# A change to a kernel

A Trainium2 kernel in raw Bass. Each change is traced through the code before it is run; then its result is given, and at the end why.

## The inputs

From the reference program:

~~~python
D_MODEL = 1024
BATCH = 1
SEQ = 256
DEPTH = 2
HEAD_DIM = 64
ATTN_Q_HEADS = 8
ATTN_KV_HEADS = 2
ATTN_GROUP = ATTN_Q_HEADS // ATTN_KV_HEADS
WINDOW = 128
BLOCK = 128
SPAN = BLOCK + 2 * WINDOW
N_BUCKETS = 32
MAX_DISTANCE = 128
DN_HEADS = 8
DN_DK = 64
DN_DV = 64
DN_CONV = 5
DN_CHUNK = 64
POOL_WINDOWS = (2, 4, 8, 16)
N_POOL_GROUPS = 4
POOL_GROUP = 128
ATTN_W = ATTN_Q_HEADS * HEAD_DIM
KV_W = ATTN_KV_HEADS * HEAD_DIM
DN_QK_W = DN_HEADS * DN_DK
DN_V_W = DN_HEADS * DN_DV
DN_CONV_CH = 2 * DN_QK_W + DN_V_W
POOL_W = N_POOL_GROUPS * POOL_GROUP
BRANCH_W = 512
N_BRANCH = 3
SPLIT_SIZES = (ATTN_W, KV_W, KV_W, DN_QK_W, DN_QK_W, DN_V_W, DN_V_W, 4 * DN_HEADS, POOL_W, N_BRANCH * D_MODEL)
IN_COLS = sum(SPLIT_SIZES)
D_FF = 2816
N_EXPERTS = 8
TOP_K = 2
D_FF_EXPERT = 3584
N_DENSE = (DEPTH + 1) // 2
N_MOE = DEPTH // 2
DEEPNORM_ALPHA = (2.0 * DEPTH) ** 0.25
DEEPNORM_BETA = (8.0 * DEPTH) ** -0.25
LN_EPS = 1e-5
RMS_EPS = 1e-6
NEG_INF = -1e30
f32 = jnp.float32
~~~

The reference program's inputs, by name, type and shape:

~~~text
x: float32 [1, 256, 1024]
w_in: float32 [2, 1024, 6432]
attn_sink: float32 [2, 8]
rel_bias: float32 [32, 8]
conv_w: float32 [2, 5, 1536]
a_log: float32 [2, 2, 8]
dt_bias: float32 [2, 2, 8]
dn_norm_w: float32 [2, 64]
pool_w: float32 [2, 4, 128, 128]
pool_scale: float32 [2, 512]
w_branch: float32 [2, 3, 512, 1024]
w_out: float32 [2, 1024, 1024]
ln1_g: float32 [2, 1024]
ln1_b: float32 [2, 1024]
ln2_g: float32 [2, 1024]
ln2_b: float32 [2, 1024]
ffn_w1: float32 [1, 1024, 2816]
ffn_w3: float32 [1, 1024, 2816]
ffn_w2: float32 [1, 2816, 1024]
router_w: float32 [1, 1024, 8]
moe_wg: float32 [1, 8, 1024, 3584]
moe_wu: float32 [1, 8, 1024, 3584]
moe_wd: float32 [1, 8, 3584, 1024]
~~~

## The kernel

This version passes the check below. Parts that the changes do not touch are left out, as marked.

~~~python
import math
from contextlib import ExitStack
import numpy as np
import concourse.bass as bass
from concourse import mybir
F32 = mybir.dt.float32
F32R = mybir.dt.float32r
I32 = mybir.dt.int32
U32 = mybir.dt.uint32
ALU = mybir.AluOpType
ACT = mybir.ActivationFunctionType
AX = mybir.AxisListType
P = 128
DEPTH = 2
SEQ = 256
NT = SEQ // P
D = 1024
KT = D // P
HD = 64
QH, KVH = 8, 2
DNH = 8
CONV = 5
CHUNK = 64
BR = 512
BT = BR // P
NB = 3
N_BUCKETS = 32
MAX_DISTANCE = 128
WINDOW = 128
STRIP = 3 * P
POOL_WINDOWS = (2, 4, 8, 16)
DFF = 2816
DFFE = 3584
NE = 8
ALPHA = (2.0 * DEPTH) ** 0.25
LN_EPS = 1e-5
NEG = -1e30
LEVELS = 6
C_Q, C_K, C_DQ, C_DK, C_DV, C_Z, C_AB, C_PU, C_G = 0, 512, 768, 1280, 1792, 2304, 2816, 2848, 3360
CAP = 96
TOP_K = 2
MAXP = (SEQ * TOP_K + NE * (CAP - 1)) // CAP
SLOT = 4096
SUB = 1024
HI_BUFS = 4
MIX_SLOTS, DENSE_SLOTS, MOE_SLOTS = 4, 6, 7
SETS = [(0, 0), (1, 1), (0, 1), (1, 0)]
HEAD_AT = [2 * (w % 4) + w // 4 for w in range(DNH)]
CONST = {}
# ... lines 50 to 69 left out
def pool_table():
    t = np.arange(SEQ)
    out = np.zeros((SEQ, len(POOL_WINDOWS), SEQ), np.float32)
    for g, w in enumerate(POOL_WINDOWS):
        r = w // 2
        count = (np.minimum(t + r, SEQ - 1) - np.maximum(t - r, 0) + 1).astype(np.float32)
        out[:, g, :] = (np.abs(t[:, None] - t[None, :]) <= r) / count[None, :] - np.eye(SEQ)
    return np.ascontiguousarray(out.reshape(NT, P, len(POOL_WINDOWS), SEQ).transpose(1, 0, 2, 3))
def bucket_table():
    rel = np.arange(-255, 257)
    nb = N_BUCKETS // 2
    max_exact = nb // 2
    n = np.abs(rel)
    large = max_exact + (np.log(np.maximum(n, 1) / max_exact) / np.log(MAX_DISTANCE / max_exact)
                         * (nb - max_exact)).astype(np.int32)
    large = np.minimum(large, nb - 1)
    bucket = np.where(rel > 0, nb, 0) + np.where(n < max_exact, n, large)
    hot = (np.arange(N_BUCKETS)[:, None] == bucket[None, :]).astype(np.float32)
    mask = np.where(n <= WINDOW, 0.0, NEG).astype(np.float32)
    return hot, np.ascontiguousarray(np.broadcast_to(mask, (QH, 512)))
class Ring:
    def __init__(self):
        self.slot, self.full, self.before, self.last = {}, {}, {}, {}
        self.count = [0] * MOE_SLOTS
    def add(self, name, slot, loads=1):
        self.slot[name] = slot
        self.count[slot] += 16 * loads
        self.full[name] = self.count[slot]
        self.before[name] = self.last.get(slot)
        self.last[slot] = name
GATE_ORDER = (2, 0, 1)
def mixer_ring():
    r = Ring()
    names = ["dk", "dq", "dv", "kvab", "q", "z", "pu", "pool"]
    for n in GATE_ORDER:
        names += [f"gate{n}0", f"gate{n}1", f"branch{n}"]
    names += ["out0", "out1"]
    for k, name in enumerate(names):
        r.add(name, k % MIX_SLOTS, {"kvab": 2, "branch0": 2}.get(name, 1))
    return r
def build(nc, A, out):
    es = ExitStack()
    with es:
        def sb(name, n, dt=F32, p=P):
            return es.enter_context(nc.sbuf_tensor(name, [p, n], dt))
        def sem(name):
            return es.enter_context(nc.semaphore(name))
        at = {}
        def sb_at(name, n):
            t = sb(name, n)
            at[name] = nc.sbuf_base - 4 * n
            return t
# ... lines 122 to 125 left out
        M = sb_at("M", 24064)
# ... lines 127 to 138 left out
        ps = [es.enter_context(nc.psum_tensor(f"ps{i}", [P, 512], F32)) for i in range(8)]
        def C(name):
            a, b = CONST[name]
            return cst[:, a:b]
# ... lines 143 to 145 left out
        hT = hT_mem[:, :].rearrange("p (k s) -> p k s", k=KT)
        strip = strip_mem[:, :].rearrange("p (h c) -> p h c", h=QH)
        ab = ab_mem[:, :].rearrange("p (t c) -> p t c", t=NT)
        def m(at, n, k=None):
            v = M[:, at:at + n]
            return v if k is None else v.rearrange("p (k n) -> p k n", k=k)
        def r_view(name, under, start, n):
            return nc.alloc_sbuf_tensor_at(name, [P, n], F32R, offset=at[under] + 4 * start)
        oAT = m(0, 1024, BT)
# ... lines 155 to 161 left out
        S = m(8192, 1024).rearrange("p (d k n) -> p d k n", d=2, k=4)
# ... lines 163 to 173 left out
        AT = m(W0 + 1024, 1024, DNH)
        XT = m(W0 + 2048, 1024, DNH)
        X = m(W0 + 3072, 1024, DNH)
        AL = m(W0 + 4096, 1024, DNH)
# ... lines 178 to 188 left out
        PT = m(18944, 1024, 2)
# ... lines 190 to 194 left out
        gtmp = m(10240, 1024, 2)
        mT = m(0, 2048, KT)
        lng = m(2048, 1024)
        lnb = m(3072, 1024)
        sg = m(4096, 512, 2)
        aT = m(4608, 1024, 4)
        acc = m(4096, 2048, NT)
        disp = m(6144, 192, NT)
        comb = m(6336, 192, NT)
        combT = m(6528, 256, NT)
        y = m(6784, 1024)
        sge = m(7808, 1024, 2)
        ae = m(8832, 1024, 2)
# ... lines 208 to 218 left out
        router = m(10600, KT * NE, KT)
        def carve(mem, at=0):
            at = [at]
            def take(n, k=None):
                v = mem[:, at[0]:at[0] + n]
                at[0] += n
                return v if k is None else v.rearrange("p (k n) -> p k n", k=k)
            return take
# ... lines 227 to 243 left out
        cnt, nch, end, sbase = take(8), take(8), take(8), take(8)
# ... lines 245 to 248 left out
        idf = take(MAXP)
        def slot(s):
            return ring_mem[:, s * SLOT:(s + 1) * SLOT] if s < MIX_SLOTS else m(11776 + (s - MIX_SLOTS) * SLOT, SLOT)
        def w_lo(s):
            return lo_ring[:, s * SLOT:(s + 1) * SLOT] if s < MIX_SLOTS else lo_extra[:, (s - MIX_SLOTS) * SLOT:(s - MIX_SLOTS + 1) * SLOT]
        ring = mixer_ring()
        dense = mixer_ring()
        used = {"dk": ("p1_mm", 4), "dq": ("p1_mm", 8), "dv": ("p1_mm", 12), "kvab": ("p1_mm", 17), "q": ("p1_mm", 21),
                "z": ("p1_mm", 23), "pu": ("p1_mm", 25), "pool": ("pool_mm", 1)}
        for a, n in enumerate(GATE_ORDER):
            used[f"gate{n}0"], used[f"gate{n}1"] = ("gate_mm", 4 * a + 2), ("gate_mm", 4 * a + 4)
            used[f"branch{n}"] = ("up_mm", 4 * a + 4)
        used["out0"], used["out1"] = ("out_mm", 2), ("out_mm", 4)
        FB = [(f, min(512, DFF - f)) for f in range(0, DFF, 512)]
        for b in range(len(FB)):
            for j, w in enumerate("guw"):
                dense.add(f"{w}{b}", (3 * b + j) % DENSE_SLOTS)
                used[f"{w}{b}"] = ("dn_mm" if w == "w" else "upf_mm", (FB[b][0] + FB[b][1]) // P)
        NFB = DFFE // 512
        moe = mixer_ring()
        PASS_ORDER = ["g0", "u0"] + [f"{w}{b + (w != 'w')}" for b in range(NFB - 1) for w in "guw"] + [f"w{NFB - 1}"]
        for k, name in enumerate(PASS_ORDER):
            moe.add(name, k % MOE_SLOTS)
        PARTS = SLOT // SUB
        SUBS = PARTS * len(PASS_ORDER)
        last_part = {name: PARTS * k + PARTS - 1 for k, name in enumerate(PASS_ORDER)}
        PASS_CHUNKS = 3 * NFB
        PASS_ROUNDS = PASS_CHUNKS // MOE_SLOTS
        assert PASS_CHUNKS % MOE_SLOTS == 0
        def after_part(n, product, turned_a, combine, tokens):
            lead = HI_BUFS - 1
            for b in range(NFB):
                if n == last_part[f"u{b}"] + lead:
                    product(b)
                if n == (last_part[f"g{b + 1}"] if b < NFB - 1 else last_part[f"u{b}"] + 1) + lead:
                    turned_a(b)
            if n == last_part["g1"] + lead:
                combine()
            if n == last_part[f"u{NFB - 1}"] + lead:
                tokens()
# ... lines 289 to 299 left out
        N_PARAMS = 5
        cleared, by_name = [], {}
        def lsem(name):
            cleared.append(sem(name))
            by_name[name] = cleared[-1]
            return cleared[-1]
        full = [lsem(f"full{s}") for s in range(MOE_SLOTS)]
        tr_mm, tr_a, tr_d = lsem("tr_mm"), lsem("tr_a"), lsem("tr_d")
# ... lines 308 to 323 left out
        s_zero, ws_mm, vn_done, st_mm, sc_done, s_done, o_ev = (lsem(n) for n in ("s_zero", "ws_mm", "vn_done", "st_mm", "sc_done", "s_done", "o_ev"))
        zn_done, osq_done, or_v, or_a, od_done, ot_mm, ot_ev = (lsem(n) for n in ("zn_done", "osq_done", "or_v", "or_a", "od_done", "ot_mm", "ot_ev"))
        gate_mm, gate_ev, up_mm, up_ev, mrg = lsem("gate_mm"), lsem("gate_ev"), lsem("up_mm"), lsem("up_ev"), lsem("mrg")
        mt_mm, mt_a, mt_d, out_mm = lsem("mt_mm"), lsem("mt_a"), lsem("mt_d"), lsem("out_mm")
        res1, lnv, lna = lsem("res1"), lsem("lnv"), lsem("lna")
        ln1_done = lsem("ln1_done")
        upf_mm, sg_ev, af_ev, dn_mm = lsem("upf_mm"), lsem("sg_ev"), lsem("af_ev"), lsem("dn_mm")
        res2, ln2_half, layer_done, arrived = (lsem(n) for n in ("res2", "ln2_half", "layer_done", "arrived"))
        rl_mm, rl_v, rl_a, rc_mm, ids_done = (lsem(n) for n in ("rl_mm", "rl_v", "rl_a", "rc_mm", "ids_done"))
        dispv, xg_mm, xgh_ev, xgl_ev = (lsem(n) for n in ("dispv", "xg_mm", "xgh_ev", "xgl_ev"))
        part_hi, part_lo, part_mm = lsem("part_hi"), lsem("part_lo"), lsem("part_mm")
        at_mm, ath_ev, atl_ev = lsem("at_mm"), lsem("ath_ev"), lsem("atl_ev")
        ct_mm, ct_ev, ya_ev, yd_ev, cb_mm, acc_add = (lsem(n) for n in ("ct_mm", "ct_ev", "ya_ev", "yd_ev", "cb_mm", "acc_add"))
        N_P1 = 25
        block = es.enter_context(nc.Block())
        @block.sync
        def _(sp):
            sp.dma_start(cst[:, :], A["consts"]).then_inc(consts_in, 16)
            sp.dma_start(h, A["x"][0].rearrange("(t p) d -> p t d", p=P)).then_inc(x_in, 16)
            with sp.Fori(0, DEPTH) as l:
# ... lines 344 to 346 left out
                def wait_used(name):
                    which, value = used[name]
                    sp.wait_ge(by_name[which], value)
                def put(name, src, at=0):
                    s = ring.slot[name]
                    if ring.before[name] and at == 0:
                        wait_used(ring.before[name])
                    n = src.shape[1] * src.shape[2]
                    dst = slot(s)[:, at:at + n].rearrange("p (k n) -> p k n", k=src.shape[1])
                    sp.dma_start(dst, src).then_inc(full[s], 16)
                put("dk", w_in[:, :, C_DK:C_DK + 512])
                put("dq", w_in[:, :, C_DQ:C_DQ + 512])
# ... lines 359 to 365 left out
                for n in GATE_ORDER:
# ... lines 367 to 370 left out
                    if n == 0:
# ... lines 372 to 375 left out
                        for e in range(2):
                            sp.dma_start(dst[HD * e:HD * e + HD], src[e]).then_inc(full[s], 16)
                    else:
                        put(f"branch{n}", wb.rearrange("(t p) n -> p t n", p=P))
                for hf in range(2):
                    put(f"out{hf}", w_out[:, :, hf * 512:hf * 512 + 512])
                def put_dense(name, src):
                    s = dense.slot[name]
                    if dense.before[name]:
                        wait_used(dense.before[name])
                    elif s == MIX_SLOTS:
                        sp.wait_ge(ot_ev, 2)
                    n = src.shape[1] * src.shape[2]
                    sp.dma_start(slot(s)[:, 0:n].rearrange("p (k n) -> p k n", k=src.shape[1]), src).then_inc(full[s], 16)
                with sp.If(l < 1):
                    g, u, w = A["ffn_w1"][0], A["ffn_w3"][0], A["ffn_w2"][0]
# ... lines 392 to 432 left out
                def row(name, n):
                    return A[name][bass.ds(l, 1)].to_broadcast([P, n])
# ... lines 435 to 457 left out
                    def head(v):
                        return v.rearrange("p (h c) -> p h c", h=DNH)
                    def scale(v):
                        return v.rearrange("p (h c) -> p h c", c=1).to_broadcast([P, DNH, HD])
# ... lines 462 to 537 left out
        def _(pe):
            t = nc.tensor
            def mm(o, a, b, start=True, stop=True, shared=False):
                return t.matmul(o, a, b, start=start, stop=stop, skip_group_check=shared)
            pe.wait_ge(consts_in, 16)
            pe.wait_ge(rel_in, 48)
            mm(ps[0][0:QH, :], M[0:N_BUCKETS, 512:520], M[0:N_BUCKETS, 0:512]).then_inc(rows_mm, 1)
            pe.wait_ge(rows_ev, 1)
            pe.wait_ge(x_in, 16)
            with pe.Fori(0, DEPTH) as l:
                def loaded(r, name):
                    pe.wait_ge(full[r.slot[name]], r.full[name])
                def turn_h(first):
                    for i in range(4):
                        T, kq = i // 2, i % 2
                        for j in range(4):
                            k = 4 * kq + j
                            last = t.transpose(ps[i][:, j * P:j * P + P], h[:, T, k * P:k * P + P], ident)
                        last.then_inc(tr_mm, 1)
                    pe.wait_ge(tr_a, 2 * first + 2)
                    pe.wait_ge(tr_d, 2 * first + 2)
                turn_h(0)
                unit = [0]
                def p1(kind, name, col, ncol, width, T=None):
                    u = unit[0]
                    if u >= 4:
                        pe.wait_ge(p1_ev, u - 3)
                    loaded(ring, name)
                    w = slot(ring.slot[name])[:, col:col + KT * width].rearrange("p (k n) -> p k n", k=KT)
                    o = ps[4 + u % 4]
                    for k in range(KT):
                        if kind == "T":
                            last = mm(o[:, 0:SEQ], w[:, k, ncol:ncol + P], hT[:, k, :], k == 0, k == KT - 1)
                        else:
                            last = mm(o[:, 0:width], hT[:, k, T * P:T * P + P], w[:, k, :], k == 0, k == KT - 1)
                    last.then_inc(p1_mm, 1)
                    unit[0] += 1
# ... lines 575 to 604 left out
                def score(n):
                    e = n % 2
                    if n < 4:
                        pe.wait_ge(rs_done, 2 * n + 1)
                    else:
                        pe.wait_ge(sc_ev, n - 3)
                    for i in (n - e, n - e + 1):
                        Q, tt, r = i // 4, i % 4, HD * e
                        last = mm(ps[n % 4][:, (i % 2) * SEQ:(i % 2) * SEQ + SEQ], qA[r:r + HD, tt, Q * P:Q * P + P], kA[r:r + HD, :])
                    last.then_inc(sc_mm, 1)
# ... lines 615 to 632 left out
                B = slot(ring.slot["pool"])[:, 0:2048].rearrange("p (t g s) -> p t g s", t=NT, g=BT)
                for b in range(2):
                    pe.wait_ge(kv_ev, b + 1)
                    for g2 in range(2):
                        grp = 2 * b + g2
                        for T in range(NT):
                            last = mm(ps[4 + b][:, g2 * SEQ:g2 * SEQ + SEQ], pu[:, T, grp * P:grp * P + P], B[:, T, grp, :],
                                      T == 0, T == NT - 1)
# ... lines 641 to 824 left out
                    w = slot(ring.slot[f"out{hf}"]).rearrange("p (k n) -> p k n", k=KT)
                    for T in range(NT):
                        for k in range(KT):
                            last = mm(ps[4 + 2 * hf + T][:, :], mT[:, k, T * P:T * P + P], w[:, k, :], k == 0, k == KT - 1)
                        last.then_inc(out_mm, 1)
                pe.wait_ge(ln1_done, NT)
                turn_h(1)
                pe.wait_ge(res1, 4)
                with pe.If(l < 1):
                    NF = DFF // P
                    def up(f):
                        b, j = f // 4, f % 4
                        n = FB[b][1]
                        if j == 0:
                            loaded(dense, f"g{b}")
                            loaded(dense, f"u{b}")
                        if f >= 2:
                            pe.wait_ge(af_ev, f - 1)
                        for q, w in enumerate("gu"):
                            wv = slot(dense.slot[f"{w}{b}"])[:, 0:KT * n].rearrange("p (k n) -> p k n", k=KT)
                            for k in range(KT):
                                last = mm(ps[f % 2][:, q * SEQ:q * SEQ + SEQ], wv[:, k, j * P:j * P + P], hT[:, k, :],
                                          k == 0, k == KT - 1)
                        last.then_inc(upf_mm, 1)
                    def down(f):
                        b, j = f // 4, f % 4
                        if j == 0:
                            loaded(dense, f"w{b}")
                        wv = slot(dense.slot[f"w{b}"]).rearrange("p (k n) -> p k n", k=4)
                        pe.wait_ge(af_ev, f + 1)
                        for T in range(NT):
                            for dh in range(2):
                                last = mm(ps[4 + 2 * T + dh][:, :], aT[:, f % 4, T * P:T * P + P],
                                          wv[:, j, dh * 512:dh * 512 + 512], f == 0, f == NF - 1)
                        last.then_inc(dn_mm, 1)
                    up(0)
                    for f in range(1, NF):
                        up(f)
                        down(f - 1)
                    down(NF - 1)
                with pe.Else():
                    pe.wait_ge(router_in, 16)
                    for T in range(NT):
                        for k in range(KT):
                            last = mm(ps[T][:, 0:NE], hT[:, k, T * P:T * P + P], router[:, k, :], k == 0, k == KT - 1)
                        last.then_inc(rl_mm, 1)
                    pe.wait_ge(rl_v, 12)
                    one = scal[:, 3:4].to_broadcast([P, P])
# ... lines 873 to 875 left out
                    mm(ps[2][:, 16:24], one, sel[:, 0, :], True, False)
                    mm(ps[2][:, 16:24], one, sel[:, 1, :], False, True).then_inc(rc_mm, 1)
                    pe.wait_ge(ids_done, 1)
                    pe.sem_inc(part_mm, SUBS)
                    def gather():
                        for k in range(KT):
                            for T in range(NT):
                                last = mm(ps[2 + k // 4][:, (k % 4) * CAP:(k % 4) * CAP + CAP], h[:, T, k * P:k * P + P],
                                          disp[:, T, :], T == 0, T == NT - 1)
                        last.then_inc(xg_mm, 1)
# ... lines 886 to 888 left out
                    with pe.Fori(0, MAXP) as p:
                        with pe.If(p < total):
                            def part(name, s):
                                n = last_part[name] - (PARTS - 1) + s
                                pe.wait_ge(part_lo, p * SUBS + (n + 1))
                                at_hi = (n % HI_BUFS) * SUB
                                return w_hi[:, at_hi:at_hi + SUB], w_lo(moe.slot[name])[:, s * SUB:s * SUB + SUB]
                            def up(w, b):
                                o = ps[2 * (b % 2) + (w == "u")][0:CAP, :]
                                for s in range(PARTS):
                                    hi, lo = part(f"{w}{b}", s)
                                    for j in range(SUB // 512):
                                        k = (SUB // 512) * s + j
                                        hi_j, lo_j = hi[:, j * 512:j * 512 + 512], lo[:, j * 512:j * 512 + 512]
                                        mm(o, xgh[:, k, :], hi_j, k == 0, False)
                                        mm(o, xgh[:, k, :], lo_j, False, False)
                                        last = mm(o, xgl[:, k, :], hi_j, False, k == KT - 1)
                                    last.then_inc(part_mm, 1)
                            def turn_a(b):
                                pe.wait_ge(af_ev, p * NFB + (b + 1))
                                if b == NFB - 1:
                                    pe.wait_ge(atl_ev, p * NFB + b)
                                for j in range(4):
                                    last = t.transpose(ps[6][:, j * CAP:j * CAP + CAP], ae[0:CAP, b % 2, j * P:j * P + P], ident[0:CAP, 0:CAP])
                                last.then_inc(at_mm, 1)
                            def down(b):
                                pe.wait_ge(atl_ev, p * NFB + (b + 1))
                                for s in range(PARTS):
                                    hi, lo = part(f"w{b}", s)
                                    for a, w, stop in ((ath, hi, False), (ath, lo, False), (atl, hi, True)):
                                        for dh in range(2):
                                            last = mm(ps[4 + dh][0:CAP, :], a[:, b % 2, s, :], w[:, dh * 512:dh * 512 + 512],
                                                      b == 0 and s == 0 and a is ath and w is hi,
                                                      b == NFB - 1 and s == PARTS - 1 and stop)
                                    last.then_inc(part_mm, 1)
                            pe.wait_ge(xgl_ev, p * 2 + 2)
                            up("g", 0)
# ... lines 926 to 957 left out
        def _(act):
            def f(o, i, func=ACT.Copy, **kw):
                return nc.scalar.activation(o, i, func, **kw)
# ... lines 961 to 963 left out
            with act.Fori(0, DEPTH) as l:
                def turned(mm_sem, a_sem, dst, base):
                    for i in (0, 2):
                        T, kq = i // 2, i % 2
                        act.wait_ge(mm_sem, 4 * base + i + 1)
                        f(dst[:, 4 * kq:4 * kq + 4, T * P:T * P + P],
                          ps[i][:, :].rearrange("p (j q) -> p j q", j=4)).then_inc(a_sem, 1)
# ... lines 971 to 974 left out
                def evac(u):
                    act.wait_ge(p1_mm, u + 1)
                    n = dst[u].shape[1]
                    f(dst[u], ps[4 + u % 4][:, 0:n], ACT.Silu if u in (21, 22) else ACT.Copy).then_inc(p1_ev, 1)
                def silu(j):
                    v = (kT, qT, vT)[j // 2][:, 2 * (j % 2):2 * (j % 2) + 2, :]
                    act.wait_ge(conv_st, 10 * (j + 1))
                    f(v, v, ACT.Silu).then_inc(silu_done, 1)
# ... lines 983 to 1021 left out
                for i in range(8):
# ... lines 1023 to 1026 left out
                    if i % 4 == 3:
                        Q = i // 4
# ... lines 1029 to 1055 left out
                def scan_out(n):
                    for d in range(2):
                        c, k = (n if d == 0 else 3 - n), 2 * n + d
                        r = CHUNK * (c % 2)
                        act.wait_ge(st_mm, k + 1)
                        f(osum[r:r + CHUNK, c // 2, :], ps[3 * d + 1][r:r + CHUNK, :]).then_inc(o_ev, 1)
# ... lines 1062 to 1081 left out
                def norm(which):
                    for T in range(NT):
                        act.wait_ge(lnv, 10 * which + 3 * T + 3)
                        f(rstd[:, T:T + 1], bag[:, T, 1:2], ACT.Ln, bias=epsln).then_inc(lna, 1)
                        act.wait_ge(lna, 4 * which + 2 * T + 1)
                        f(rstd[:, T:T + 1], rstd[:, T:T + 1], ACT.Exp, scale=-0.5).then_inc(lna, 1)
                norm(0)
                turned(tr_mm, tr_a, hT, 1)
                with act.If(l < 1):
                    for ft in range(DFF // P):
                        act.wait_ge(upf_mm, ft + 1)
                        if ft >= 2:
                            act.wait_ge(af_ev, ft - 1)
                        f(sg[:, ft % 2, :], ps[ft % 2][:, 0:SEQ], ACT.Silu).then_inc(sg_ev, 1)
                    norm(1)
                with act.Else():
                    act.wait_ge(rl_v, 13)
                    f(e12, dm12, ACT.Exp).then_inc(rl_a, 1)
                    act.wait_ge(ids_done, 1)
                    def xg_out(count):
                        act.wait_ge(xg_mm, count)
                        for b in range(2):
                            f(xgh[:, 4 * b:4 * b + 4, :], ps[2 + b][:, 0:4 * CAP].rearrange("p (j c) -> p j c", j=4)).then_inc(xgh_ev, 1)
                    xg_out(1)
                    total = act.value_load(ids[0:1, MAXP:MAXP + 1], min_val=1, max_val=MAXP)
                    with act.Fori(0, MAXP) as p:
                        with act.If(p < total):
                            def silu(b):
                                act.wait_ge(part_mm, p * SUBS + (SUBS + last_part[f"u{b}"] + 1))
                                f(sge[0:CAP, b % 2, :], ps[2 * (b % 2)][0:CAP, :], ACT.Silu).then_inc(sg_ev, 1)
                            def a_out(b):
                                act.wait_ge(at_mm, p * NFB + (b + 1))
                                f(ath[:, b % 2, :, :], ps[6][:, 0:4 * CAP].rearrange("p (j c) -> p j c", j=4)).then_inc(ath_ev, 1)
                            def comb_out():
                                act.wait_ge(ct_mm, p + 1)
                                f(combT[0:CAP, :, :], ps[7][0:CAP, 0:NT * P].rearrange("p (t c) -> p t c", t=NT)).then_inc(ct_ev, 1)
                            for n in range(SUBS):
                                name, s = PASS_ORDER[n // PARTS], n % PARTS
                                if s == 0:
                                    act.wait_ge(full[moe.slot[name]], p * (16 * PASS_ROUNDS) + moe.full[name])
                                act.wait_ge(part_mm, p * SUBS + (SUBS + n + 1 - HI_BUFS))
                                at_hi = (n % HI_BUFS) * SUB
                                f(w_hi[:, at_hi:at_hi + SUB], slot(moe.slot[name])[:, s * SUB:s * SUB + SUB]).then_inc(part_hi, 1)
                                after_part(n, silu, a_out, comb_out, lambda: xg_out(p + 2))
                            act.wait_ge(part_mm, p * SUBS + 2 * SUBS)
                            f(y[0:CAP, 0:512], ps[4][0:CAP, :]).then_inc(ya_ev, 1)
                    norm(1)
# ... lines 1129 to 1132 left out
        def _(dve):
            v = nc.vector
            def tt(o, a, b, op):
                return v.tensor_tensor(o, a, b, op)
            def stt(o, a, s, b, op0, op1):
                return v.scalar_tensor_tensor(out=o, in0=a, scalar=s, in1=b, op0=op0, op1=op1)
            def ts(o, a, s1, s2, op0, op1=None):
                return v.tensor_scalar(o, a, s1, s2, op0, op1) if op1 is not None else v.tensor_scalar(o, a, s1, None, op0)
            def over(x, *shape):
                return x.rearrange("p (h c) -> p h c", c=1).to_broadcast([P, x.shape[1], shape[0]])
            def again(x, k):
                return x.rearrange("p (a n) -> p a n", a=1).to_broadcast([P, k, x.shape[1]])
# ... lines 1145 to 1147 left out
            with dve.Fori(0, DEPTH) as l:
                def turned(mm_sem, d_sem, dst, base):
                    for i in (1, 3):
                        T, kq = i // 2, i % 2
                        dve.wait_ge(mm_sem, 4 * base + i + 1)
                        v.tensor_copy(dst[:, 4 * kq:4 * kq + 4, T * P:T * P + P],
                                      ps[i][:, :].rearrange("p (j q) -> p j q", j=4)).then_inc(d_sem, 1)
# ... lines 1155 to 1228 left out
                    def quad(x, b):
                        return x[:, 4 * b:4 * b + 4, :].rearrange("p h c -> p (h c)")
# ... lines 1231 to 1250 left out
                def scan_step(n):
                    for d in range(2):
# ... lines 1253 to 1255 left out
                        tt(vnew[r:r + CHUNK, n % 2, :], u_s[kp][r:r + CHUNK, :], ps[3 * d][r:r + CHUNK, :],
                           ALU.subtract).then_inc(vn_done, 1)
                    for d in range(2):
                        c, k = (n if d == 0 else 3 - n), 2 * n + d
# ... lines 1260 to 1302 left out
                def norm(which, rows_in, done_half, done):
                    b0 = 10 * which
                    for T in range(NT):
                        for hf in range(2):
                            v.bn_stats(bst[:, T, 6 * hf:6 * hf + 6], h[:, T, hf * 512:hf * 512 + 512]).then_inc(lnv, 1)
                        dve.wait_ge(lnv, b0 + 3 * T + 2)
                        v.bn_aggr(bag[:, T, :], bst[:, T, :]).then_inc(lnv, 1)
                    dve.wait_ge(rows_in, l * 32 + 32)
                    for T in range(NT):
                        dve.wait_ge(lna, 4 * which + 2 * T + 2)
                        ts(h[:, T, :], h[:, T, :], bag[:, T, 0:1], rstd[:, T:T + 1], ALU.subtract, ALU.mult).then_inc(lnv, 1)
                        dve.wait_ge(lnv, b0 + 6 + 2 * T + 1)
                        tt(h[:, T, :], h[:, T, :], lng, ALU.mult).then_inc(lnv, 1)
                        dve.wait_ge(lnv, b0 + 6 + 2 * T + 2)
                        if T == 1 and which:
                            dve.wait_ge(done_half, 1)
                        tt(h[:, T, :], h[:, T, :], lnb, ALU.add).then_inc(done_half if T == 0 else done, 1)
                dve.wait_ge(res1, 4)
                norm(0, ln1_in, ln1_done, ln1_done)
                turned(tr_mm, tr_d, hT, 1)
                with dve.If(l < 1):
                    for ft in range(DFF // P):
                        dve.wait_ge(sg_ev, ft + 1)
                        if ft >= 4:
                            dve.wait_ge(dn_mm, ft - 3)
                        tt(aT[:, ft % 4, :], sg[:, ft % 2, :], ps[ft % 2][:, SEQ:2 * SEQ], ALU.mult).then_inc(af_ev, 1)
                    dve.wait_ge(dn_mm, DFF // P)
                    for i in range(4):
                        T, dh = i // 2, i % 2
                        hv = h[:, T, dh * 512:dh * 512 + 512]
                        stt(hv, hv, ALPHA, ps[4 + i][:, :], ALU.mult, ALU.add).then_inc(res2, 1)
                    dve.wait_ge(res2, 4)
                    norm(1, ln2_in, ln2_half, layer_done)
                with dve.Else():
                    for T in range(NT):
                        dve.wait_ge(rl_mm, T + 1)
                        v.tensor_copy(lg[:, T, :], ps[T][:, 0:NE]).then_inc(rl_v, 1)
                    for T in range(NT):
                        dve.wait_ge(rl_v, T + 1)
                        v.max(m8[:, T, :], lg[:, T, :]).then_inc(rl_v, 1)
                    for T in range(NT):
# ... lines 1344 to 1352 left out
                    tt(sel, oh[:, 0], oh[:, 1], ALU.add).then_inc(rl_v, 1)
                    tt(dm12, m8[:, :, 1], m8[:, :, 0], ALU.subtract).then_inc(rl_v, 1)
                    dve.wait_ge(rl_a, 1)
                    ts(e12p, e12, 1.0, None, ALU.add).then_inc(rl_v, 1)
# ... lines 1357 to 1370 left out
                    dve.wait_ge(rl_v, step)
                    v.tensor_tensor_scan(end, scal[:, 3:4].to_broadcast([P, NE]), nch, 0.0, ALU.mult, ALU.add).then_inc(rl_v, 1)
                    dve.wait_ge(rl_v, step + 1)
                    tt(sbase, end, nch, ALU.subtract).then_inc(rl_v, 1)
                    dve.wait_ge(rl_v, step + 2)
                    stt(slot_e, again(sbase, NT), float(CAP), pos, ALU.mult, ALU.add).then_inc(rl_v, 1)
# ... lines 1377 to 1380 left out
                    for k in range(TOP_K):
                        v.tensor_reduce(rslot[:, :, k], pick[:, k], AX.X, ALU.add).then_inc(rl_v, 1)
                    tt(cmp_p, C("pass_no").rearrange("p (n e) -> p n e", e=NE), again(end, MAXP), ALU.is_ge).then_inc(rl_v, 1)
                    dve.wait_ge(rl_v, step + 8)
                    v.tensor_reduce(idf, cmp_p, AX.X, ALU.add).then_inc(rl_v, 1)
                    dve.wait_ge(rl_v, step + 9)
                    ts(ids[:, 0:MAXP], idf, float(NE - 1), None, ALU.min).then_inc(rl_v, 1)
                    v.tensor_copy(ids[:, MAXP:MAXP + 1], end[:, NE - 1:NE]).then_inc(rl_v, 1)
                    ts(acc, h, ALPHA, None, ALU.mult).then_inc(rl_v, 1)
                    dve.wait_ge(rl_v, step + 12)
                    dve.sem_inc(acc_add, 4)
                    dve.sem_inc(ids_done, 1)
                    def dispatch(turn):
                        for T in range(NT):
# ... lines 1395 to 1405 left out
                            ts(rslot[:, T, :], rslot[:, T, :], float(-CAP), None, ALU.add).then_inc(dispv, 1)
                    def xg_low(count, first):
                        for b in range(2):
                            dve.wait_ge(xgh_ev, count + (first + b))
                            tt(xgl[:, 4 * b:4 * b + 4, :], ps[2 + b][:, 0:4 * CAP].rearrange("p (j c) -> p j c", j=4),
                               xgh[:, 4 * b:4 * b + 4, :].bitcast(F32), ALU.subtract).then_inc(xgl_ev, 1)
# ... lines 1412 to 1416 left out
                            def mult(b):
                                dve.wait_ge(sg_ev, p * NFB + (b + 1))
                                tt(ae[0:CAP, b % 2, :], sge[0:CAP, b % 2, :], ps[2 * (b % 2) + 1][0:CAP, :], ALU.mult).then_inc(af_ev, 1)
                            def a_low(b):
                                dve.wait_ge(ath_ev, p * NFB + (b + 1))
                                tt(atl[:, b % 2, :, :], ps[6][:, 0:4 * CAP].rearrange("p (j c) -> p j c", j=4),
                                   ath[:, b % 2, :, :].bitcast(F32), ALU.subtract).then_inc(atl_ev, 1)
                            def next_dispatch():
                                dve.wait_ge(ct_mm, p + 1)
                                dispatch(p)
# ... lines 1427 to 1449 left out
_INS = ["x", "w_in", "w_branch", "w_out", "pool_w", "rel_bias", "dn_norm_w", "ln1_g", "ln1_b", "ln2_g", "ln2_b",
        "ffn_w1", "ffn_w3", "ffn_w2", "router_w", "moe_wg", "moe_wu", "moe_wd"]
def kernel(**inputs):
# ... lines 1453 to 1470 left out
    A = {n: nc.dram_tensor(f"in_{n}", x.shape, F32, kind="ExternalInput").ap() for n, x in a.items()}
    A["rows"] = nc.dram_tensor("rows", (QH, P, 512), F32, kind="Internal").ap()
    out = nc.dram_tensor("out", (1, SEQ, D), F32, kind="ExternalOutput").ap()
# ... lines 1474 to 1477 left out
~~~

## The check

Each version is built for the chip and then run in the instruction-level simulator with its race detector on. The run must end, and the outputs must be finite and agree with the reference within bounds. A version can fail by a data race, a semaphore race, a deadlock, NaN or inf, wrong values, a read of memory that it has not written, or a refusal by the build. The simulator fills memory that was never written with NaN and refuses most reads of bytes that still belong to an earlier tile. The race detector takes semaphore waits and drains, with what follows from them, as order. Queue order serves between TensorE's matmuls and transposes, except in the row-tile case below; on another engine it does not order a compute instruction's write after an earlier compute instruction's read, whatever the distance. It also counts as data races, when nothing orders them, two engines on one PSUM bank and 32-partition quadrant, reads included; two matmuls from different row tiles of one tiling mode into one bank and quadrant; and two Pool instructions in which different Q7 cores both read or both write the same 16 partitions, the cores being counted from each operand's start partition. A wait on an engine's compute instruction covers its earlier compute instructions. Most reads of SBUF or PSUM bytes last written under another tensor's name are refused, padding included.

## Change 1, to the kernel above

~~~diff
--- before.py
+++ after.py
@@ -198,6 +198,11 @@
         lnb = m(3072, 1024)
         sg = m(4096, 512, 2)
         aT = m(4608, 1024, 4)
+        hTh = r_view("hTh", "hT", 0, KT * SEQ)[:, :].rearrange("p (k s) -> p k s", k=KT)
+        hTl = r_view("hTl", "M", 0, KT * SEQ)[:, :].rearrange("p (k s) -> p k s", k=KT)
+        dath = r_view("dath", "M", 5632, 1024)[:, :].rearrange("p (b s) -> p b s", b=4)
+        datl = r_view("datl", "M", 6656, 1024)[:, :].rearrange("p (b s) -> p b s", b=4)
+        dw_hi = r_view("dw_hi", "M", 7680, HI_BUFS * SUB)
         acc = m(4096, 2048, NT)
         disp = m(6144, 192, NT)
         comb = m(6336, 192, NT)
@@ -260,12 +265,23 @@
             used[f"branch{n}"] = ("up_mm", 4 * a + 4)
         used["out0"], used["out1"] = ("out_mm", 2), ("out_mm", 4)
         FB = [(f, min(512, DFF - f)) for f in range(0, DFF, 512)]
+        NF = DFF // P
+        DPARTS = [("g", 0), ("u", 0)] + [(w, f + (w != "w")) for f in range(NF - 1) for w in "guw"] + [("w", NF - 1)]
         for b in range(len(FB)):
             for j, w in enumerate("guw"):
                 dense.add(f"{w}{b}", (3 * b + j) % DENSE_SLOTS)
-                used[f"{w}{b}"] = ("dn_mm" if w == "w" else "upf_mm", (FB[b][0] + FB[b][1]) // P)
+                used[f"{w}{b}"] = ("part_mm", DPARTS.index((w, (FB[b][0] + FB[b][1]) // P - 1)) + 1)
         NFB = DFFE // 512
         moe = mixer_ring()
+        def dense_part(mem, w, f):
+            b, j = f // 4, f % 4
+            if w == "w":
+                return mem(dense.slot[f"w{b}"])[:, j * SUB:j * SUB + SUB]
+            n = FB[b][1]
+            return mem(dense.slot[f"{w}{b}"])[:, 0:KT * n].rearrange("p (k n) -> p k n", k=KT)[:, :, j * P:j * P + P]
+        def dense_hi(n, w):
+            v = dw_hi[:, (n % HI_BUFS) * SUB:(n % HI_BUFS) * SUB + SUB]
+            return v if w == "w" else v.rearrange("p (k n) -> p k n", k=KT)
         PASS_ORDER = ["g0", "u0"] + [f"{w}{b + (w != 'w')}" for b in range(NFB - 1) for w in "guw"] + [f"w{NFB - 1}"]
         for k, name in enumerate(PASS_ORDER):
             moe.add(name, k % MOE_SLOTS)
@@ -275,6 +291,14 @@
         PASS_CHUNKS = 3 * NFB
         PASS_ROUNDS = PASS_CHUNKS // MOE_SLOTS
         assert PASS_CHUNKS % MOE_SLOTS == 0
+        def beside_dense(n, product, split):
+            end = n == len(DPARTS) - 1
+            for f in range(NF):
+                at_n = DPARTS.index(("u", f)) + HI_BUFS - 1
+                if n == at_n or end and at_n > n:
+                    product(f)
+                if n == at_n + 1 or end and at_n + 1 > n:
+                    split(f)
         def after_part(n, product, turned_a, combine, tokens):
             lead = HI_BUFS - 1
             for b in range(NFB):
@@ -327,12 +351,13 @@
         mt_mm, mt_a, mt_d, out_mm = lsem("mt_mm"), lsem("mt_a"), lsem("mt_d"), lsem("out_mm")
         res1, lnv, lna = lsem("res1"), lsem("lnv"), lsem("lna")
         ln1_done = lsem("ln1_done")
-        upf_mm, sg_ev, af_ev, dn_mm = lsem("upf_mm"), lsem("sg_ev"), lsem("af_ev"), lsem("dn_mm")
+        sg_ev, af_ev = lsem("sg_ev"), lsem("af_ev")
         res2, ln2_half, layer_done, arrived = (lsem(n) for n in ("res2", "ln2_half", "layer_done", "arrived"))
         rl_mm, rl_v, rl_a, rc_mm, ids_done = (lsem(n) for n in ("rl_mm", "rl_v", "rl_a", "rc_mm", "ids_done"))
         dispv, xg_mm, xgh_ev, xgl_ev = (lsem(n) for n in ("dispv", "xg_mm", "xgh_ev", "xgl_ev"))
         part_hi, part_lo, part_mm = lsem("part_hi"), lsem("part_lo"), lsem("part_mm")
         at_mm, ath_ev, atl_ev = lsem("at_mm"), lsem("ath_ev"), lsem("atl_ev")
+        dath_ev, datl_ev = lsem("dath_ev"), lsem("datl_ev")
         ct_mm, ct_ev, ya_ev, yd_ev, cb_mm, acc_add = (lsem(n) for n in ("ct_mm", "ct_ev", "ya_ev", "yd_ev", "cb_mm", "acc_add"))
         N_P1 = 25
         block = es.enter_context(nc.Block())
@@ -547,16 +572,16 @@
             with pe.Fori(0, DEPTH) as l:
                 def loaded(r, name):
                     pe.wait_ge(full[r.slot[name]], r.full[name])
-                def turn_h(first):
+                def turn_h():
                     for i in range(4):
                         T, kq = i // 2, i % 2
                         for j in range(4):
                             k = 4 * kq + j
                             last = t.transpose(ps[i][:, j * P:j * P + P], h[:, T, k * P:k * P + P], ident)
                         last.then_inc(tr_mm, 1)
-                    pe.wait_ge(tr_a, 2 * first + 2)
-                    pe.wait_ge(tr_d, 2 * first + 2)
-                turn_h(0)
+                turn_h()
+                pe.wait_ge(tr_a, 2)
+                pe.wait_ge(tr_d, 2)
                 unit = [0]
                 def p1(kind, name, col, ncol, width, T=None):
                     u = unit[0]
@@ -828,41 +853,41 @@
                             last = mm(ps[4 + 2 * hf + T][:, :], mT[:, k, T * P:T * P + P], w[:, k, :], k == 0, k == KT - 1)
                         last.then_inc(out_mm, 1)
                 pe.wait_ge(ln1_done, NT)
-                turn_h(1)
+                turn_h()
                 pe.wait_ge(res1, 4)
                 with pe.If(l < 1):
-                    NF = DFF // P
-                    def up(f):
-                        b, j = f // 4, f % 4
-                        n = FB[b][1]
-                        if j == 0:
-                            loaded(dense, f"g{b}")
-                            loaded(dense, f"u{b}")
-                        if f >= 2:
+                    pe.wait_ge(tr_d, 6)
+                    def up(n, w, f):
+                        if w == "g" and f >= 2:
                             pe.wait_ge(af_ev, f - 1)
-                        for q, w in enumerate("gu"):
-                            wv = slot(dense.slot[f"{w}{b}"])[:, 0:KT * n].rearrange("p (k n) -> p k n", k=KT)
-                            for k in range(KT):
-                                last = mm(ps[f % 2][:, q * SEQ:q * SEQ + SEQ], wv[:, k, j * P:j * P + P], hT[:, k, :],
-                                          k == 0, k == KT - 1)
-                        last.then_inc(upf_mm, 1)
-                    def down(f):
-                        b, j = f // 4, f % 4
-                        if j == 0:
-                            loaded(dense, f"w{b}")
-                        wv = slot(dense.slot[f"w{b}"]).rearrange("p (k n) -> p k n", k=4)
-                        pe.wait_ge(af_ev, f + 1)
+                        pe.wait_ge(part_lo, n + 1)
+                        hi, lo = dense_hi(n, w), dense_part(w_lo, w, f)
+                        o = ps[f % 2][:, 0:SEQ] if w == "g" else ps[f % 2][:, SEQ:2 * SEQ]
+                        for k in range(KT):
+                            mm(o, hi[:, k, :], hTh[:, k, :], k == 0, False)
+                            mm(o, hi[:, k, :], hTl[:, k, :], False, False)
+                            last = mm(o, lo[:, k, :], hTh[:, k, :], False, k == KT - 1)
+                        last.then_inc(part_mm, 1)
+                    def down(n, f):
+                        pe.wait_ge(datl_ev, f + 1)
+                        pe.wait_ge(part_lo, n + 1)
+                        hi, lo = dense_hi(n, "w"), dense_part(w_lo, "w", f)
                         for T in range(NT):
+                            ah, al = dath[:, f % 4, T * P:T * P + P], datl[:, f % 4, T * P:T * P + P]
                             for dh in range(2):
-                                last = mm(ps[4 + 2 * T + dh][:, :], aT[:, f % 4, T * P:T * P + P],
-                                          wv[:, j, dh * 512:dh * 512 + 512], f == 0, f == NF - 1)
-                        last.then_inc(dn_mm, 1)
-                    up(0)
-                    for f in range(1, NF):
-                        up(f)
-                        down(f - 1)
-                    down(NF - 1)
+                                o, c = ps[4 + 2 * T + dh][:, :], slice(dh * 512, dh * 512 + 512)
+                                mm(o, ah, hi[:, c], f == 0, False)
+                                mm(o, ah, lo[:, c], False, False)
+                                last = mm(o, al, hi[:, c], False, f == NF - 1)
+                        last.then_inc(part_mm, 1)
+                    for n, (w, f) in enumerate(DPARTS):
+                        if w == "w":
+                            down(n, f)
+                        else:
+                            up(n, w, f)
                 with pe.Else():
+                    pe.wait_ge(tr_a, 4)
+                    pe.wait_ge(tr_d, 4)
                     pe.wait_ge(router_in, 16)
                     for T in range(NT):
                         for k in range(KT):
@@ -1086,15 +1111,31 @@
                         act.wait_ge(lna, 4 * which + 2 * T + 1)
                         f(rstd[:, T:T + 1], rstd[:, T:T + 1], ACT.Exp, scale=-0.5).then_inc(lna, 1)
                 norm(0)
-                turned(tr_mm, tr_a, hT, 1)
                 with act.If(l < 1):
-                    for ft in range(DFF // P):
-                        act.wait_ge(upf_mm, ft + 1)
+                    for i in range(4):
+                        act.wait_ge(tr_mm, 4 + i + 1)
+                        f(hTh[:, 4 * (i % 2):4 * (i % 2) + 4, (i // 2) * P:(i // 2) * P + P],
+                          ps[i][:, :].rearrange("p (j q) -> p j q", j=4)).then_inc(tr_a, 1)
+                    def silu_tile(ft):
+                        act.wait_ge(part_mm, DPARTS.index(("g", ft)) + 1)
                         if ft >= 2:
                             act.wait_ge(af_ev, ft - 1)
                         f(sg[:, ft % 2, :], ps[ft % 2][:, 0:SEQ], ACT.Silu).then_inc(sg_ev, 1)
+                    def a_hi(ft):
+                        act.wait_ge(af_ev, ft + 1)
+                        if ft >= 4:
+                            act.wait_ge(part_mm, DPARTS.index(("w", ft - 4)) + 1)
+                        f(dath[:, ft % 4, :], aT[:, ft % 4, :]).then_inc(dath_ev, 1)
+                    for n, (w, ft) in enumerate(DPARTS):
+                        if n < 2 * DENSE_SLOTS or ft % 4 == 0:
+                            act.wait_ge(full[dense.slot[f"{w}{ft // 4}"]], dense.full[f"{w}{ft // 4}"])
+                        if n >= HI_BUFS:
+                            act.wait_ge(part_mm, n + 1 - HI_BUFS)
+                        f(dense_hi(n, w), dense_part(slot, w, ft)).then_inc(part_hi, 1)
+                        beside_dense(n, silu_tile, a_hi)
                     norm(1)
                 with act.Else():
+                    turned(tr_mm, tr_a, hT, 1)
                     act.wait_ge(rl_v, 13)
                     f(e12, dm12, ACT.Exp).then_inc(rl_a, 1)
                     act.wait_ge(ids_done, 1)
@@ -1319,14 +1360,26 @@
                         tt(h[:, T, :], h[:, T, :], lnb, ALU.add).then_inc(done_half if T == 0 else done, 1)
                 dve.wait_ge(res1, 4)
                 norm(0, ln1_in, ln1_done, ln1_done)
-                turned(tr_mm, tr_d, hT, 1)
                 with dve.If(l < 1):
-                    for ft in range(DFF // P):
+                    for i in range(4):
+                        c = (slice(4 * (i % 2), 4 * (i % 2) + 4), slice((i // 2) * P, (i // 2) * P + P))
+                        dve.wait_ge(tr_a, 2 + i + 1)
+                        tt(hTl[:, c[0], c[1]], ps[i][:, :].rearrange("p (j q) -> p j q", j=4), hTh[:, c[0], c[1]].bitcast(F32),
+                           ALU.subtract).then_inc(tr_d, 1)
+                    def product(ft):
                         dve.wait_ge(sg_ev, ft + 1)
+                        dve.wait_ge(part_mm, DPARTS.index(("u", ft)) + 1)
                         if ft >= 4:
-                            dve.wait_ge(dn_mm, ft - 3)
+                            dve.wait_ge(datl_ev, ft - 3)
                         tt(aT[:, ft % 4, :], sg[:, ft % 2, :], ps[ft % 2][:, SEQ:2 * SEQ], ALU.mult).then_inc(af_ev, 1)
-                    dve.wait_ge(dn_mm, DFF // P)
+                    def a_lo(ft):
+                        dve.wait_ge(dath_ev, ft + 1)
+                        tt(datl[:, ft % 4, :], aT[:, ft % 4, :], dath[:, ft % 4, :].bitcast(F32), ALU.subtract).then_inc(datl_ev, 1)
+                    for n, (w, ft) in enumerate(DPARTS):
+                        dve.wait_ge(part_hi, n + 1)
+                        tt(dense_part(w_lo, w, ft), dense_part(slot, w, ft), dense_hi(n, w).bitcast(F32), ALU.subtract).then_inc(part_lo, 1)
+                        beside_dense(n, product, a_lo)
+                    dve.wait_ge(part_mm, len(DPARTS))
                     for i in range(4):
                         T, dh = i // 2, i % 2
                         hv = h[:, T, dh * 512:dh * 512 + 512]
@@ -1334,6 +1387,7 @@
                     dve.wait_ge(res2, 4)
                     norm(1, ln2_in, ln2_half, layer_done)
                 with dve.Else():
+                    turned(tr_mm, tr_d, hT, 1)
                     for T in range(NT):
                         dve.wait_ge(rl_mm, T + 1)
                         v.tensor_copy(lg[:, T, :], ps[T][:, 0:NE]).then_inc(rl_v, 1)
~~~

### Trace

**Step 1, the hunks in order.**
- Views: `hTh` over hT. Over M: `hTl` 0..2048, `dath` 5632..6656, `datl` 6656..7680, `dw_hi` 7680..11776.
- `DPARTS` (66 parts), `used` for dense chunks moved to `part_mm`, and helpers `dense_part` and `dense_hi`.
- `beside_dense`: places `product(f)` and `split(f)` after certain parts.
- Semaphores: `upf_mm` and `dn_mm` go, `dath_ev` and `datl_ev` come.
- PE: `turn_h` loses its waits. The dense branch becomes three F32R products per k on ps[0], ps[1] and ps[4..7]. The MoE branch gets waits on tr_a and tr_d.
- ACT: four hTh evacuations, `silu_tile`, `a_hi`, and the weight high parts.
- DVE: four hTl differences, `product`, `a_lo`, and the weight low parts. `turned` moves into Else.

**Step 2, indices of DPARTS.** The list runs g0, u0, g1, u1, w0, g2, u2, w1, and so on. So g0=0, u0=1; for f≥1, g_f=3f-1 and u_f=3f. w_f=3f+4 up to w20=64, and w21=65. The length is 2+63+1=66, as `part_mm` at 66 expects.

**Step 3, memory.** `dw_hi` is 4·1024 words from 7680, ending at 11776, exactly where slot 4 begins. sg and aT end at 5632, where dath begins. lng and lnb at 2048..4096 lie above hTl. Do the new views collide with live data? mT (0..2048) was last read by the out matmuls. ACT's `norm(0)` waits on `lnv`, which DVE raises after `res1`, so the M users of the merge are behind. `router` at 10600 belongs to the MoE branch of the next layer. The declarations of `hT_mem`, `lo_ring` and `lo_extra` are left out, so `at["hT"]` cannot be checked.

**Step 4, the second transposition.** PE raises tr_mm to 5..8. ACT waits `tr_mm, 4 + i + 1`, reads ps[i], writes hTh and raises tr_a to 3..6. DVE waits `tr_a, 2 + i + 1` before reading the same bank and hTh. ACT and DVE are therefore ordered on each bank. PE waits `tr_d, 6` (2+4) before writing ps[0], and that covers all four readers. In Else, tr_a and tr_d reach 4 through `turned`. No gap here.

**Step 5, weight parts.** For part n, ACT waits for the chunk's load at its first tile (ft%4==0, with redundant waits below n=12), then `part_mm, n + 1 - HI_BUFS`, then writes the dw_hi slot n%4. DVE waits `part_hi, n + 1` and writes low. PE waits `part_lo, n + 1`. At n=4, slot 0 of dw_hi is rewritten after part_mm≥1, so PE has read part 0, and DVE had read it before. A chunk's ring slot is released at the part_mm of its last tile: g0's is f=3, n=8, value 9. PE's completion there implies both ACT's and DVE's reads. That chain is sound.

**Step 6, the silu read. Is the bank quiet when ACT reads it?** PE writes both halves of one bank:
`o = ps[f % 2][:, 0:SEQ] if w == "g" else ps[f % 2][:, SEQ:2 * SEQ]`.
Both halves make up 512 fp32, one 2 KiB bank, on all 128 partitions. ACT reads with
`act.wait_ge(part_mm, DPARTS.index(("g", ft)) + 1)` and then
`f(sg[:, ft % 2, :], ps[ft % 2][:, 0:SEQ], ACT.Silu)`.
That wait covers g alone. Part u comes next on PE and targets the same bank.

Trip f=0: `at_n` = 1+4-1 = 4. On ACT, n=0..3 have no part_mm wait; n=4 waits part_mm≥1; silu_tile(0) waits part_mm≥1. PE raises 1 at the end of g0 and goes straight to u0, whose only wait is `part_lo, 2`. ACT had issued part_hi 2 long before. So u0's 24 matmuls into ps[0][:, 256:512] and the Silu read of ps[0][:, 0:256] have nothing between them.

**Step 7, does any other wait close it?** Could the general wait help? At n=idx(u_f)+3 it is part_mm ≥ idx(u_f)+3+1-4 = idx(u_f), that is, parts up to g_f. u_f would need idx(u_f)+1. It falls one short for every f.

Middle trip f=10: u10=30, n=33, wait part_mm≥30; the silu wait is idx(g10)+1=30; af_ev≥9 covers product(8), which needed u8 only. Again u10 (value 31) is open.

Last trip f=21: u21=63, run at the end with n=65, wait part_mm≥62, and the silu wait is 63 (g21=62). The a_hi calls before it follow product(20), which needed only u20. This is open too.

From the other side, PE's u part does not wait on sg_ev. The wait `af_ev, f - 1` stands only for "g" and concerns the tile two back. So the pair is unordered in both directions. The removed ACT wait on `upf_mm` had been raised after u's last matmul, so it used to close this pair.

**Step 8, does the bank matter when the columns differ?** The Trainium skill's PSUM page states that any two different engines among TensorE write and ScalarE or VectorE access on one bank and 32-partition quadrant collide, disjoint columns included. The check counts the same pair as a data race.

**Step 9, the remaining waits.** DVE's product waits both sg_ev and `part_mm` of u, so its bank read is safe; g_{f+2} waits af_ev f+1. Is there a deadlock? w0 (n=4) on PE needs datl_ev 1. ACT gets there at n=5, needing part_mm≥2 and af_ev 1; product(0) needs part_mm≥2 and sg_ev 1. PE can supply 4 without w0. At f=10, w10=34 needs a_hi at n=34, which waits part_mm≥31, while PE reaches 34 freely (g11 needs af_ev 10). No cycle. aT reuse waits datl_ev ft-3, whose chain includes a_hi's read; dath reuse waits w of ft-4, and datl follows dath_ev.

**Step 10, operands.** F32R outputs of ACT and DVE feed PE as in the MoE branch. Each product's operands are both F32R, at most 512 columns wide. The group flags start on the first product (k==0 or f==0) and stop on the last. u's start clears bits of a finished g group, not its data. DVE instructions take one PSUM input each. Nothing is illegal on the printed lines.

**Step 11, weighing.** The pair in steps 6 and 7 is unordered for all 22 tiles, first at f=0 of the dense layer, whatever the schedule. The hidden declarations are an open but lesser risk. The forecast is a data race: ACT's Silu read of ps[0] against PE's u0 matmuls in the same bank.

Verdict before the run: it fails with a data race (chance of passing: 4 in 100).

### Result

The version failed with a data race.

~~~text
PsumBankConflict: PSUM bank conflict (core 0): Activation READ(ps0) and the earlier PE WRITE(ps0) both use PSUM bank 0, partitions 0-31, and nothing orders them: the earlier instruction is PE instruction #1459 and engine Activation is only synchronized with PE instructions through #1441.
Prior Instruction I-2615 :  PE Matmult out=[dt.float32@ps0_set+256:[[512, 128], [1, 256]]] in=[dt.float32r@hTh_49_set+1280:[[2048, 128], [1, 256]], dt.float32r@lo_ring_57_set+6656:[[16384, 128], [1, 128]]] start_tensor_calc=False stop_tensor_calc=False tile_size=(128, 128) tile_position=(0, 0) 
Current Instruction I-5378 : ACT Activation wait:S[part_mm]>=1 out=[dt.float32@M_set+4096:[[24064, 128], [1, 256]]] in=[dt.float32@ps0_set:[[512, 128], [1, 256]], 0, 1, 0] func=ActivationFunctionType.Silu  update:S[sg_ev]++1
~~~

## Trying a fix

Step 6 found it: I-5378 is `silu_tile(0)`, whose `part_mm` wait of 1 reaches PE #1441, the end of g0. I-2615, #1459, is a u0 matmul into ps0 columns from 256. ACT must wait for u's count; its own wait suffices.

~~~diff
--- before.py
+++ after.py
@@ -1118,5 +1118,5 @@
                           ps[i][:, :].rearrange("p (j q) -> p j q", j=4)).then_inc(tr_a, 1)
                     def silu_tile(ft):
-                        act.wait_ge(part_mm, DPARTS.index(("g", ft)) + 1)
+                        act.wait_ge(part_mm, DPARTS.index(("u", ft)) + 1)
                         if ft >= 2:
                             act.wait_ge(af_ev, ft - 1)
~~~

Both groups of a tile now end before Silu reads, and the next write to that bank waits on `af_ev`, which follows `sg_ev`. No cycle appears: u's high and low parts precede this wait on ACT and DVE, the last tile included. The remaining risk is hidden code: bytes in `M` that layer 1 may read after `dw_hi` or `hTl` overwrote them. A pass is likely. Chance of passing: 82 in 100.

The patched version passed the check.

The run confirms that the pair is ordered and that neither the raised count of the wait nor the use of `M` fails in the simulator; the patched version was not run on a chip. The patch cures the fault. It gives up only the unsafe overlap of the Silu with u's matmuls in the same bank and keeps all of the change.

## Why change 1 failed

The deciding rule stands in the check's statement, and the Trainium skill's PSUM page agrees: a TensorE write and a ScalarE read in one bank and quadrant collide even on disjoint columns, raising an error and mostly returning wrong data. In the passing kernel `upf_mm` rose after both halves and protected the read. A chip is therefore exposed to harm whenever the two overlap in time (not run).

The trace in hindsight. Steps 6 and 7 decided it, and their finding of an unordered pair holds.

Step 7 is false in "It falls one short for every f". That holds for f=0 to 20. For f=21 the general wait is 62, as the step itself says, and u21 would need 64, so it is two short. The pair is open there all the same.

Step 10 is false in "DVE instructions take one PSUM input each": `a_lo` and the weight low parts take none, both of their inputs being in SBUF.

The patched version passes the check, which clears, for the simulator, the doubts over left-out declarations in steps 3 and 11 and the no-deadlock claim of step 9. Step 3 also rested on left-out lines for when `router`, inside dw_hi's range, is loaded.

To carry over. When a change splits one completion count into a count per half of a PSUM bank, check that every reader on another engine that shares a 32-partition quadrant with those writes is ordered against the writes of both halves, not just of the half it reads. Either the reader waits for the other half's last write, or the other half's writes wait for the reader.
